# A change to a kernel

A Trainium2 kernel in raw Bass. Each change is traced through the code before it is run; then its result is given, and at the end why.

## The inputs

From the reference program:

~~~python
D_MODEL = 1024
BATCH = 1
SEQ = 1024
DEPTH = 2
DEC_BATCH = 8
DEC_SEQ = 8
PAST_LEN = 2048
PAGE_SIZE = 128
HEAD_DIM = 64
N_HEADS_A = 8
N_KV_A = 2
N_HEADS_B = 8
N_KV_B = 8
N_ATTN_HEADS = N_HEADS_A + N_HEADS_B
WINDOW_A = 128
DILATED_BRANCHES = ((128, 1), (512, 4), (2048, 16))
WINDOW_B = 2048
BLK = 128
POOL_WINDOWS = (2, 4, 8, 16)
N_POOL_GROUPS = 4
POOL_GROUP = D_MODEL // N_POOL_GROUPS
POOL_CTX = 15
D_FF = 4 * D_MODEL
N_ATTN_LAYERS = (DEPTH + 1) // 2
N_POOL_LAYERS = DEPTH // 2
RMS_EPS = 1e-6
NEG = -1e30
Q_A = N_HEADS_A * HEAD_DIM
Q_B = N_HEADS_B * HEAD_DIM
KV_A_W = N_KV_A * HEAD_DIM
KV_B_W = N_KV_B * HEAD_DIM
D_IN = Q_A + Q_B + 2 * KV_A_W + 2 * KV_B_W
D_MIX = Q_A + Q_B
kernel_name = "hybrid_swa_sink_dilated_pool_decoder_step"
_drawn_inputs = setup_inputs
def setup_inputs(seed: int = 0) -> dict:
    key = jax.random.key(seed)
    ks = jax.random.split(key, 16)
    nrm = jax.random.normal
    f32 = jnp.float32
    buf_a = min(WINDOW_A, PAST_LEN)
    buf_b = min(WINDOW_B, PAST_LEN)
    return {
        'x_prompt': nrm(ks[0], (BATCH, SEQ, D_MODEL), f32),
        'x_sample': nrm(ks[1], (DEC_BATCH, DEC_SEQ, D_MODEL), f32),
        'cache_a_k': nrm(ks[2], (N_ATTN_LAYERS, DEC_BATCH, buf_a, N_KV_A, HEAD_DIM), f32),
        'cache_a_v': nrm(ks[3], (N_ATTN_LAYERS, DEC_BATCH, buf_a, N_KV_A, HEAD_DIM), f32),
        'cache_b_k': nrm(ks[4], (N_ATTN_LAYERS, DEC_BATCH, buf_b, N_KV_B, HEAD_DIM), f32),
        'cache_b_v': nrm(ks[5], (N_ATTN_LAYERS, DEC_BATCH, buf_b, N_KV_B, HEAD_DIM), f32),
        'state_pool': nrm(ks[6], (N_POOL_LAYERS, DEC_BATCH, POOL_CTX, D_MODEL), f32),
        'norm_g': 1.0 + 0.05 * nrm(ks[7], (DEPTH, 4, D_MODEL), f32),
        'attn_w_in': nrm(ks[8], (N_ATTN_LAYERS, D_MODEL, D_IN), f32) * D_MODEL ** -0.5,
        'attn_w_out': nrm(ks[9], (N_ATTN_LAYERS, D_MIX, D_MODEL), f32) * D_MIX ** -0.5,
        'attn_sinks': 0.5 * nrm(ks[10], (N_ATTN_LAYERS, N_HEADS_A), f32),
        'pool_w': nrm(ks[11], (N_POOL_LAYERS, N_POOL_GROUPS, POOL_GROUP, POOL_GROUP), f32) * POOL_GROUP ** -0.5,
        'pool_scale': 1.0 + 0.1 * nrm(ks[12], (N_POOL_LAYERS, D_MODEL), f32),
        'mlp_w1': nrm(ks[13], (DEPTH, D_MODEL, D_FF), f32) * D_MODEL ** -0.5,
        'mlp_w2': nrm(ks[14], (DEPTH, D_FF, D_MODEL), f32) * D_FF ** -0.5,
    }
def setup_inputs(seed=0):
    import zlib
    import numpy as np
    out = dict(_drawn_inputs(seed))
    spreads = {}
    factors = {}
    for name, (base, spread) in spreads.items():
        noise = np.random.default_rng([zlib.crc32(name.encode()), seed]).standard_normal(out[name].shape)
        drawn = base * np.exp(spread * noise) if base else spread * noise
        out[name] = __import__('jax').numpy.asarray(drawn.astype(out[name].dtype))
    for name, factor in factors.items():
        out[name] = (out[name] * factor).astype(out[name].dtype)
    return out
~~~

## The kernel

This version passes the check below. Parts that the changes do not touch are left out, as marked.

~~~python
from contextlib import ExitStack
from dataclasses import dataclass, field
import numpy as np
import concourse.bass as bass
from concourse import mybir
F32 = mybir.dt.float32
F32R = mybir.dt.float32r
BF16 = mybir.dt.bfloat16
ALU = mybir.AluOpType
ACT = mybir.ActivationFunctionType
AX = mybir.AxisListType
P = 128
D = 1024
# ... lines 14 to 17 left out
NS = NB * NQ
TOK = SEQ + NS
PT = SEQ // P
NT = PT + 1
TOKEN_CHUNKS = ((0, 384), (384, 384), (768, 320))
HD = 64
# ... lines 24 to 34 left out
FAR = PAST - 512
FAR_TILES = FAR // 2 // P
NEAR_TILES = 512 // P
CT = FAR_TILES + NEAR_TILES
# ... lines 39 to 49 left out
def shape_constants():
# ... lines 51 to 54 left out
    rows = np.empty((CT, P), np.int64)
# ... lines 56 to 101 left out
class Core:
# ... lines 103 to 114 left out
    def at(self, name, offset, shape, dt=F32):
        return self.nc.alloc_sbuf_tensor_at(name, shape, dt, offset=offset)
    def sem(self, name):
        self.stage_sems.append(self.nc.alloc_semaphore(name=name))
        return self.stage_sems[-1]
# ... lines 120 to 127 left out
    def banks(self, first, n, width=512):
        return self.ps[:, first:first + n, :].rearrange("p a b -> p (a b)")[:, 0:n * 512 if width == 512 else width]
    def feature_banks(self, first):
        return self.banks(first, 2).rearrange("p (k c) -> p k c", k=KT)
# ... lines 132 to 151 left out
def root(core, pool, ms, rstd, shifted, ready, t):
    nc = core.nc
    col = slice(t, t + 1)
    nc.gpsimd.tensor_scalar(ms[:, col], ms[:, col], EPS, None, ALU.add).then_inc(shifted, 1)
    pool.wait_ge(shifted, t + 1)
    nc.gpsimd.tensor_tensor(rstd[:, col], ms[:, col], core.minus_half[:], ALU.pow).then_inc(ready, 1)
class PreNorm:
    def __init__(self, core, tag, gain, junk):
        self.gain, self.junk = gain, junk
        self.ms, self.rstd = core.stat(), core.stat()
        self.gain_in = core.sem(tag + "gain_in")
        self.squared = core.sem(tag + "squared")
        self.ms_shifted = core.sem(tag + "ms_shifted")
        self.rstd_ready = core.sem(tag + "rstd_ready")
        self.normed = core.sem(tag + "normed")
    def square(self, nc, act, x, t):
        if t >= 1:
            act.wait_ge(self.squared, t)
        nc.scalar.activation(self.junk, x, ACT.Square, scale=1.0 / 32,
                             accum_out=self.ms[:, t:t + 1]).then_inc(self.squared, 1)
    def root(self, core, pool, t):
        pool.wait_ge(self.squared, t + 1)
        root(core, pool, self.ms, self.rstd, self.ms_shifted, self.rstd_ready, t)
    def scale(self, nc, dve, x, out, t):
        if t == 0:
            dve.wait_ge(self.gain_in, 16)
        dve.wait_ge(self.rstd_ready, t + 1)
        nc.vector.scalar_tensor_tensor(out, x, self.rstd[:, t:t + 1], self.gain, ALU.mult, ALU.mult).then_inc(self.normed, 1)
class Turned:
# ... lines 181 to 188 left out
    def turn(self, core, pe, pre, t):
        pe.wait_ge(pre.normed, t + 1)
        n = len(self.ps)
        if t >= n:
            pe.wait_ge(self.lo_done, t - n + 1)
        for k in range(KT):
            last = core.nc.tensor.transpose(self.ps[t % n][:, k, :], self.xn[:, t % 2, k * P:(k + 1) * P],
                                            core.identity[:])
        last.then_inc(self.turned, 1)
    def take_hi(self, nc, act, t):
        act.wait_ge(self.turned, t + 1)
        c, new = new_columns(t)
        nc.scalar.activation(self.xT_hi[:, :, c], self.ps[t % len(self.ps)][:, :, new], ACT.Copy).then_inc(self.hi_done, 1)
    def take_lo(self, nc, dve, t):
        dve.wait_ge(self.hi_done, t + 1)
        c, new = new_columns(t)
        nc.vector.tensor_tensor(self.xT_lo[:, :, c], self.ps[t % len(self.ps)][:, :, new],
                                self.xT_hi[:, :, c].bitcast(F32), ALU.subtract).then_inc(self.lo_done, 1)
def in_project(core, x_src, gain, w_in, xT_hi, xT_lo, qT, kaT, kbT, v, outs):
# ... lines 208 to 212 left out
    with ExitStack() as mem:
# ... lines 214 to 235 left out
        def k_store(n, t):
            rows = slice(0, P) if t < PT else slice(P - NS, P)
# ... lines 238 to 250 left out
        with nc.Block() as block:
            @block.sync
            def _(sp):
                def load_x(t):
                    if t >= xs:
                        sp.wait_ge(pre.normed, t - xs + 1)
                    for rows, src in token_rows(*x_src, t):
                        sp.dma_start(x[rows, t % xs, :], src).then_inc(x_in[t % xs], 16)
                load_x(0)
                sp.dma_start(pre.gain, gain.partition_broadcast(P)).then_inc(pre.gain_in, 16)
# ... lines 261 to 285 left out
            def _(act):
# ... lines 287 to 293 left out
                def square(t):
                    act.wait_ge(x_in[t % xs], 16 * (t // xs + 1 + (t == PT)))
                    pre.square(nc, act, x[:, t % xs, :], t)
                def store_keys(i):
                    if (piece := k_store(*divmod(i, NT))) is not None:
                        dst, rows, cols = piece
                        act.wait_ge(kv_taken, i + 1)
                        act.dma_start(dst, k_rows[rows, i % ks, cols]).then_inc(k_stored[i % ks], 16)
# ... lines 302 to 391 left out
            def _(pe):
                def turn(i):
                    n = i // NT
                    pe.wait_ge(kv_taken, i + 1)
                    if i >= 2:
                        pe.wait_ge(kT_taken, i - 1)
                    for j in range(1 if n == 0 else 2):
                        last = nc.tensor.transpose(core.ps[:, i % 2, j * P:(j + 1) * P],
                                                   k_rows[:, i % ks, j * P:(j + 1) * P], core.identity[:])
                    last.then_inc(k_turned, 1)
# ... lines 402 to 449 left out
def cache_pair(cache, b, x):
    if x < FAR_TILES // 2:
        return cache[b].rearrange("(t m s e) c -> t m s (e c)", m=32, s=8, e=2)[x, :, 0:4, :]
    first = FAR + (x - FAR_TILES // 2) * 2 * P
    return cache[b, first:first + 2 * P, :].rearrange("(p e) c -> p (e c)", e=2)
def prompt_attention(core, qT, kaT, kbT, v, prompt_bias, sinks, keys):
# ... lines 456 to 460 left out
    with ExitStack() as mem:
# ... lines 462 to 565 left out
        with nc.Block() as block:
            @block.sync
            def _(sp):
                sp.dma_start(bias[:, 0:NH * WA], prompt_bias[:, 0:NH * WA]).then_inc(tables_in[0], 16)
                sp.dma_start(sink_b[:], sinks.partition_broadcast(P)).then_inc(tables_in[0], 16)
# ... lines 571 to 622 left out
            def _(dve):
                def take_outputs(u):
# ... lines 625 to 630 left out
                    nc.vector.tensor_tensor(qT[:, 4 * group:4 * group + 4, i * P:(i + 1) * P],
                                            core.ps[:, 6 + group, :].rearrange("p (j c) -> p j c", j=4),
                                            spread[:, x % 2, :].rearrange("p (j c) -> p j c", j=4), ALU.mult).then_inc(o_taken, 1)
                dve.wait_ge(tables_in[0], 32)
                nc.vector.tensor_scalar(neg_sink[:], sink_b[:], -1.0, None, ALU.mult).then_inc(sink_ready, 1)
                dve.wait_ge(sink_ready, 1)
                for step in range(STEPS + 1):
                    if step < U:
# ... lines 639 to 653 left out
                        nc.vector.tensor_tensor_reduce(probs[:, u % SB, 0:w], score_ps(u), table, -0.125, start,
                                                       ALU.add, ALU.min, least[:, i, d:d + 1]).then_inc(biased, 1)
# ... lines 656 to 673 left out
            def _(pe):
                def scores(u):
# ... lines 676 to 682 left out
                    for q, k in ((q_hi, k_hi), (q_hi, k_lo), (q_lo, k_hi)):
                        for c, kc, w in score_chunks(u):
                            for half in range(2):
                                rows = slice(half * HD, (half + 1) * HD)
# ... lines 687 to 691 left out
                def turn(n):
                    u, g, k = groups[n]
                    if n >= 2:
                        wait_for_copy(n - 2)
                    if is_spread(n):
                        i, j, _ = parts_of(u)
                        pe.wait_ge(rden_ready, u // NH + 1)
                        for p in range(4):
                            for half in range(2):
                                d = 2 * (j - 3 + p) + half
                                last = nc.tensor.matmul(core.ps[half * HD:(half + 1) * HD, 4 + n % 2, p * P:(p + 1) * P],
                                                        rden[:, i, d:d + 1].to_broadcast([P, HD]), core.identity[:],
                                                        start=True, stop=True)
                        last.then_inc(turned, 1)
                        return
                    if g == 0:
                        pe.wait_ge(exped, u + 2)
                    for half in range(2):
                        for t in range(k):
                            c = (half * k + t) * P
                            last = nc.tensor.transpose(core.ps[:, 4 + n % 2, c:c + P],
                                                       probs[:, (u + half) % SB, (g + t) * P:(g + t + 1) * P],
                                                       core.identity[:])
                    last.then_inc(turned, 1)
# ... lines 716 to 757 left out
def sample_attention(core, mem, qT, kaT, kbT, v, cache, sinks, bias_b, bias_a, keys):
# ... lines 759 to 808 left out
    PG = [(0, 4), (4, 4), (8, 3), (None, 2)]
# ... lines 810 to 815 left out
    at = {x: n for n, x in enumerate(order)}
# ... lines 817 to 822 left out
    def copy_entry(copy, n):
# ... lines 824 to 828 left out
        first, count = PG[x]
# ... lines 830 to 845 left out
    def sync(sp):
# ... lines 847 to 864 left out
        for h in range(NH):
            sp.dma_start(sink[h * NQ:(h + 1) * NQ, :],
                         sinks[h:h + 1].partition_broadcast(NQ)).then_inc(tables_in, 16)
# ... lines 868 to 902 left out
    def vector(dve):
# ... lines 904 to 909 left out
        def softmax(b):
# ... lines 911 to 917 left out
            nc.vector.tensor_tensor_reduce(pb[:, x, 0:W], score_b[:, 0:W], table_b[:, 0:W], 0.125, NEG,
                                           ALU.add, ALU.max, m_cache[:, b, 0:1]).then_inc(cache_biased, 1)
            nc.vector.tensor_tensor_reduce(pa[:, x, 0:P], score_a[:, 0:P], table_a[:, 0:P], 0.125, sink[:, 0:1],
                                           ALU.add, ALU.max, m_cache[0:HQ, b, 1:2]).then_inc(cache_biased, 1)
            dve.wait_ge(cache_biased, 2 * (b + 1))
            nc.vector.tensor_tensor_reduce(pb[:, x, own], score_b[:, W:W + NQ], table_b[:, W:W + NQ], 0.125,
                                           m_cache[:, b, 0:1], ALU.add, ALU.max, m[:, b, 0:1]).then_inc(biased, 1)
# ... lines 925 to 928 left out
            nc.vector.tensor_scalar(neg_m[:, b], m[:, b], -1.0, None, ALU.mult).then_inc(negated, 1)
        def normaliser(b):
            dve.wait_ge(exped, b + 1)
            nc.vector.tensor_tensor(den_sum[:, b], den[:, b, 0:2], den[:, b, 2:4], ALU.add).then_inc(den_ready, 1)
            dve.wait_ge(den_ready, 2 * b + 1)
            nc.vector.tensor_tensor(den_sum[0:HQ, b, 1:2], den_sum[0:HQ, b, 1:2], den[0:HQ, b, 4:5],
                                    ALU.add).then_inc(den_ready, 1)
            dve.wait_ge(den_ready, 2 * b + 2)
            nc.vector.reciprocal(rden[:, b], den_sum[:, b]).then_inc(rden_ready, 1)
        def o_copy(b):
# ... lines 939 to 943 left out
            nc.vector.tensor_scalar(o[0:HQ, P:2 * P], core.ps[0:HQ, 3, P:2 * P], rden[0:HQ, b, 1:2], None,
                                    ALU.mult).then_inc(o_copied, 1)
        def o_take(b):
            dve.wait_ge(o_turned, b + 1)
            for half in range(2):
                rows = slice(half * HD, (half + 1) * HD)
# ... lines 950 to 958 left out
        for half in range(2):
            rows = slice(half * HD, (half + 1) * HD)
# ... lines 961 to 985 left out
    def tensor(pe):
# ... lines 987 to 1021 left out
        def turn_probs(b):
            pe.wait_ge(exped, b + 1)
            for g, (first, count) in enumerate(PG):
                n = at["prob", b, g]
                bank_free(n)
                for x in range(count):
                    if first is None:
                        last = nc.tensor.transpose(core.ps[:, bank(n), x * HQ:(x + 1) * HQ],
                                                   pa[:, b % 2, x * P:(x + 1) * P], core.identity[0:HQ, 0:HQ])
                    else:
                        last = nc.tensor.transpose(core.ps[:, bank(n), x * P:(x + 1) * P],
                                                   pb[:, b % 2, (first + x) * P:(first + x + 1) * P],
# ... lines 1034 to 1068 left out
PLACES = [0, PT] + list(range(1, PT))
class Norm:
    def __init__(self, core, tag, gain, junk):
        self.gain, self.junk = gain, junk
        self.ms, self.rstd = core.stat(), core.stat()
        self.gain_in = core.sem(tag + "gain_in")
        self.squared = core.sem(tag + "squared")
# ... lines 1076 to 1085 stand in the diff
        root(core, pool, self.ms, self.rstd, self.ms_shifted, self.rstd_ready, q)
    def scale(self, nc, dve, x, out, q, rows=slice(0, P)):
        if q == 0:
            dve.wait_ge(self.gain_in, 16)
        dve.wait_ge(self.rstd_ready, q + 1)
        nc.vector.scalar_tensor_tensor(out, x, self.rstd[rows, q:q + 1], self.gain[rows], ALU.mult,
                                       ALU.mult).then_inc(self.scaled, 1)
class Residual:
# ... lines 1094 to 1098 left out
    def load(self, sp, src, q):
        for rows, piece in token_rows(*src, PLACES[q]):
            sp.dma_start(self.x(q)[rows, :], piece).then_inc(self.x_in[q % len(self.slots)], 16)
# ... lines 1102 to 1105 left out
class Mlp:
    PARTS = 2 * NT
    def __init__(self, core, tag, w1, w2, sb, xT_hi, xT_lo):
        self.core, self.nc = core, core.nc
# ... lines 1110 to 1118 left out
        self.squared = core.sem(tag + "squared")
# ... lines 1120 to 1135 left out
    def load(self, sp, b, n, ahead=0, first=False):
# ... lines 1137 to 1140 left out
        if not first:
# ... lines 1142 to 1150 left out
    def split_hi(self, act, b, n, ahead=0, first=False):
        m = 8 * ahead + n
        act.wait_ge(self.raw_in[n % 2], b * 64 + 16 * (m // 2 + 1))
        if n in (3, 4, 5, 6):
            if not first:
                act.wait_ge(self.part_ready, b * self.PARTS)
        elif not first:
            act.wait_ge(self.up_ready, b * 4 + (4 * ahead + (3 if n == 7 else n) - 1))
        self.nc.scalar.activation(self.split_into(n)[0], self.raw_view(n), ACT.Copy).then_inc(self.hi_done, 1)
    def hidden_hi(self, act, b, i, first=False):
# ... lines 1161 to 1164 left out
        for j, (c, w) in enumerate(TOKEN_CHUNKS):
            n = 3 * i + j
            if not (first and n < 2):
                act.wait_ge(self.squared, b * 12 + (n - 1))
# ... lines 1169 to 1171 left out
            nc.scalar.activation(sb.h_hi[:, i, c:c + w], sb.relu[:, n % 2, 0:w], ACT.Square).then_inc(self.square_hi, 1)
# ... lines 1173 to 1186 left out
        self.act_block(act, 0, first=True)
# ... lines 1188 to 1194 left out
    def hidden_lo(self, dve, b, i):
        nc, sb = self.nc, self.sb
        for j, (c, w) in enumerate(TOKEN_CHUNKS):
            n = 3 * i + j
            dve.wait_ge(self.relu_done, b * 12 + (n + 1))
            nc.vector.tensor_tensor(sb.square[:, n % 2, 0:w], sb.relu[:, n % 2, 0:w], sb.relu[:, n % 2, 0:w],
                                    ALU.mult).then_inc(self.squared, 1)
            dve.wait_ge(self.squared, b * 12 + (n + 1))
# ... lines 1203 to 1224 left out
    def add_part(self, dve, b, n):
        dve.wait_ge(self.part_ready, b * self.PARTS + (n + 1))
        part = self.y_part(n)
        self.nc.vector.tensor_tensor(part, part, self.core.ps[:, 6 + n % 2, :], ALU.add).then_inc(self.part_added, 1)
    def wait_tile_added(self, eng, tile):
        eng.wait_ge(self.part_added, (NBLK - 1) * self.PARTS + 2 * (DOWN_TILES.index(tile) + 1))
    def take_sample(self, dve):
        dve.wait_ge(self.summed, 1)
        self.nc.vector.tensor_copy(self.sb.y[P - NS:P, PT, :], self.core.banks(4, 2)[P - NS:P, :]).then_inc(
# ... lines 1234 to 1274 left out
    def down(self, pe, b, first=False):
# ... lines 1276 to 1304 left out
    def pe_blocks(self, pe):
        self.up(pe, 0, 1, first=True)
# ... lines 1307 to 1309 left out
        self.down(pe, 0, first=True)
# ... lines 1311 to 1318 left out
class TrunkMemory:
# ... lines 1320 to 1328 left out
    square: object = None
OUT_TILES = [0, 1, PT] + list(range(2, PT))
def trunk(core, sample, qT, qT_offset, xT_hi, xT_lo, ins, gains, tables, x_in, x1, x3, outs):
    nc = core.nc
    KB = 1024
    end = 2 * KT * TOK * 4
    XT_HI, XT_LO = core.base, core.base + end // 2
    W1 = core.base + end
    RAW = W1 + 16 * KB
    ROWS = RAW + 8 * KB
    HID = ROWS + 16 * KB
    W2 = HID + FFB * (TOK + NS + SEQ) * 4
    RS = W2 + 32 * KB
    Y = RS + 4 * 384 * 4
    sb = TrunkMemory()
    for s in range(2):
        sb.w1_hi.append(core.at(f"t_w1_hi{s}", W1 + s * 8 * KB, [P, KT, P], F32R))
        sb.w1_lo.append(core.at(f"t_w1_lo{s}", W1 + s * 8 * KB + 4 * KB, [P, KT, P], F32R))
    sb.raw = core.at("t_raw", RAW, [P, 2, D])
    sb.h_hi = core.at("t_h_hi", HID, [P, FFB, TOK + NS], F32R)
    sb.h_lo = core.at("t_h_lo", HID + FFB * (TOK + NS) * 4, [P, FFB, SEQ], F32R)
    sb.w2_hi = core.at("t_w2_hi", W2, [P, FFB, D], F32R)
    sb.w2_lo = core.at("t_w2_lo", W2 + 16 * KB, [P, FFB, D], F32R)
    sb.relu = core.at("t_relu", RS, [P, 2, 384])
    sb.square = core.at("t_square", RS + 2 * 384 * 4, [P, 2, 384])
    sb.y = y = core.at("t_y", Y, [P, NT, D])
    rows = core.at("t_rows", ROWS, [P, 4, D])
    more_rows = core.at("t_more_rows", XT_HI, [P, 2, D])
    before = core.at("t_before", XT_HI + 8 * KB, [NB * CTX, D])
    scale_b = core.at("t_pool_scale", XT_HI + 12 * KB, [P, D])
    band = core.at("t_band", XT_HI + 16 * KB, [P, 4, 3, P])
    own = core.at("t_own", XT_HI + 22 * KB, [P, 4, NS])
    ctx = core.at("t_ctx", XT_HI + 23 * KB, [NB * CTX, 4, NS])
    yT = core.at("t_yT", XT_LO, [P, KT, TOK])
# ... lines 1363 to 1368 stand in the diff
    o_lo = core.at("o_lo", qT_offset, [P, KT, TOK], F32R)
    wo_hi = core.at("wo_hi", HID, [P, KT, D], F32R)
    out_gains = core.at("out_gains", HID + 32 * KB, [P, 2, D])
    wo_lo = core.at("wo_lo", HID + 40 * KB, [P, KT, D], F32R)
    wo_raw = core.at("wo_raw", HID + 40 * KB, [P, KT, D])
    out_xn = core.at("out_xn", W1 + 8 * KB, [P, 2, D])
    y_sample = core.at("out_y_sample", Y, [P, D])
    out_junk = core.at("out_junk", Y + 4 * KB, [P, D], BF16)
    assert Y + 6 * KB <= qT_offset and HID + 72 * KB == Y
    slots = [rows[:, s, :] for s in range(4)] + [more_rows[:, s, :] for s in range(2)]
    m0 = Mlp(core, "m0_", ins["mlp_w1"][0], ins["mlp_w2"][0], sb, xT_hi, xT_lo)
    m1 = Mlp(core, "m1_", ins["mlp_w1"][1], ins["mlp_w2"][1], sb, xT_hi, xT_lo)
    junk_rows = core.at("t_junk", RS, [P, 2, D], BF16)
    junk = [junk_rows[:, s, :] for s in range(2)]
    post0 = Norm(core, "m0_post_", sb.raw[:, 0, :], junk[0])
    pre_pool = Norm(core, "pm_pre_", sb.raw[:, 1, :], junk[1])
    post_pool = Norm(core, "pm_post_", mix_gains[:, 0, :], junk[0])
    pre1 = Norm(core, "m1_pre_", mix_gains[:, 1, :], junk[1])
    post1 = Norm(core, "m1_post_", sb.raw[:, 0, :], junk[0])
# ... lines 1388 to 1406 left out
    x3_added = core.sem("x3_added")
# ... lines 1408 to 1410 left out
    scale_in = core.sem("pm_scale_in")
    weights_in = core.sem("pm_weights_in")
    weights_scaled = core.sem("pm_weights_scaled")
    band_in = core.sem("pm_band_in")
    tables_in = core.sem("pm_tables_in")
    state_copied = core.sem("pm_state_copied")
# ... lines 1417 to 1422 stand in the diff
    xT_lo_done = core.sem("m1_xT_lo_done")
    reach = max(POOL_W)
    ALL_PARTS = NBLK * Mlp.PARTS
    def rows_of(q):
        return slice(P - NS, P) if PLACES[q] == PT else slice(0, P)
    def pooled_ps(q):
# ... lines 1429 to 1436 stand in the diff
    turn_ps = core.feature_banks(2)
    W_OUT_ORDER = (3, 4, 5, 6, 7, 0, 1, 2)
    W_OUT_EARLY = 5
    def w_out_pieces(i):
        k = W_OUT_ORDER[i]
        if k >= KT // 2:
            return [(slice(0, P), ins["attn_w_out"][k * P:(k + 1) * P, :])]
        return [(slice(h * HD, (h + 1) * HD), ins["attn_w_out"][(k + 4 * h) * HD:(k + 4 * h + 1) * HD, :])
# ... lines 1445 to 1447 left out
    def out_rows(j):
        return slice(P - NS, P) if OUT_TILES[j] == PT else slice(0, P)
    def out_ps(j):
        return core.banks((4, 6, 0, 4, 6, 4, 6, 4, 6)[j], 2)
    def out_x(j):
        return rows[:, 2 + j % 2, :]
    def o_columns(j):
        t = OUT_TILES[j]
        return slice(t * P, (t + 1) * P) if t < PT else slice(SEQ, TOK)
    def o_slot(j):
        return (0, 1, None, 0, 1, 0, 1, 0, 1)[j]
    with nc.Block() as block:
        @block.sync
        def _(sp):
# ... lines 1462 to 1464 left out
            def load_x(j):
                if j >= 2:
                    sp.wait_ge(x1_stored[j % 2], 16 * (j // 2))
                    sp.wait_ge(out_pre.scaled, j - 1)
# ... lines 1469 to 1482 left out
            sp.dma_start(out_post.gain, gains[1].partition_broadcast(P)).then_inc(out_post.gain_in, 16)
            sp.dma_start(out_pre.gain, gains[2].partition_broadcast(P)).then_inc(out_pre.gain_in, 16)
            m0.load(sp, 0, 1, first=True)
            sp.wait_ge(out_ready, 3)
            m0.load(sp, 0, 0, first=True)
# ... lines 1488 to 1497 left out
            sp.dma_start(post0.gain, gains[3].partition_broadcast(P)).then_inc(post0.gain_in, 16)
            sp.dma_start(pre_pool.gain, gains[4].partition_broadcast(P)).then_inc(pre_pool.gain_in, 16)
            sp.wait_ge(m0.up_ready, NBLK * 4)
            res0.load(sp, x1, 4)
# ... lines 1502 to 1507 stand in the diff
            res0.load(sp, x1, 5)
            for b in range(NB):
                sp.dma_start(outs["sample_pool"][b, 0:CTX - NQ, :],
                             ins["state_pool"][b * CTX + NQ:(b + 1) * CTX, :]).then_inc(state_copied, 16)
            sp.wait_ge(pre_pool.scaled, 2)
# ... lines 1513 to 1523 left out
            sp.dma_start(post_pool.gain, gains[5].partition_broadcast(P)).then_inc(post_pool.gain_in, 16)
            sp.dma_start(pre1.gain, gains[6].partition_broadcast(P)).then_inc(pre1.gain_in, 16)
            sp.wait_ge(pre_pool.scaled, NT)
            m1.load(sp, 0, 0, first=True)
            m1.load(sp, 0, 1, first=True)
            sp.dma_start(outs["prompt_pool"], res0.x(NT - 1)[P - CTX:P, :]).then_inc(pool_stored, 16)
            for q in range(NT):
                sp.wait_ge(x3_added, q + 1)
                for r, piece in stored_rows(*x3, PLACES[q]):
                    sp.dma_start(piece, y[r, PLACES[q], :]).then_inc(x3_stored, 16)
            m1.loads(sp)
# ... lines 1535 to 1538 left out
            sp.wait_ge(m1.lo_done, NBLK * 8)
            sp.dma_start(post1.gain, gains[7].partition_broadcast(P)).then_inc(post1.gain_in, 16)
            sp.wait_ge(m1.up_ready, NBLK * 4)
# ... lines 1542 to 1545 left out
                for r, piece in stored_rows(outs["y_prompt"], outs["y_sample"], PLACES[q]):
                    sp.dma_start(piece, y[r, PLACES[q], :]).then_inc(out_stored, 16)
                if q + len(slots) < NT:
                    res1.load(sp, x3, q + len(slots))
            sp.wait_ge(state_copied, 16 * NB)
# ... lines 1551 to 1559 stand in the diff
            for j in range(3, NT):
                out_post.root(core, pool, j)
# ... lines 1562 to 1573 stand in the diff
            for q in (1, 2):
                pre_pool.root(core, pool, q)
# ... lines 1576 to 1589 stand in the diff
            for q in range(NT):
                post1.root(core, pool, q)
        @block.scalar
        def _(act):
            def square_y(m, post, q):
                m.wait_whole(act, q)
                post.square(nc, act, y[:, PLACES[q], :], q)
            def square_x2(q):
                act.wait_ge(x2_added, q + 1)
                pre_pool.square(nc, act, y[:, PLACES[q], :], q)
            def take_pooled(q):
                act.wait_ge(pooled, q + 1)
                c = columns(q)
                nc.scalar.activation(yT[:, :, c], pooled_ps(q)[:, :, 0:c.stop - c.start], ACT.Copy).then_inc(yT_ready, 1)
# ... lines 1604 to 1610 stand in the diff
                pre1.square(nc, act, y[r, PLACES[q], :], q, r)
            def take_hi(q):
                act.wait_ge(turned, q + 1)
                c, new = new_columns(PLACES[q])
                nc.scalar.activation(xT_hi[:, :, c], turned_ps(q)[:, :, new], ACT.Copy).then_inc(xT_hi_done, 1)
            def split_o(j):
                if o_slot(j) is None:
# ... lines 1618 to 1630 left out
            def square_out(j):
# ... lines 1632 to 1636 left out
                out_post.square(nc, act, out_ps(j)[r, :], j, r)
            def square_x1(j):
                r = out_rows(j)
                act.wait_ge(x1_added, j + 1)
                out_pre.square(nc, act, out_x(j)[r, :], j, r)
# ... lines 1642 to 1657 left out
            act.wait_ge(out_post.squared, 1)
            square_out(1)
            act.wait_ge(out_post.squared, 2)
# ... lines 1661 to 1664 left out
            act.wait_ge(out_pre.squared, 1)
            square_x1(1)
            act.wait_ge(out_pre.squared, 2)
# ... lines 1668 to 1670 left out
            act.wait_ge(out_post.squared, 3)
            square_x1(2)
            for j in range(3, NT):
                act.wait_ge(out_pre.squared, j)
# ... lines 1675 to 1678 left out
                act.wait_ge(out_post.squared, j + 1)
                square_x1(j)
                if j == 5:
                    m0.split_hi(act, 0, 0, first=True)
            take_out_hi(NT - 1)
            m0.split_hi(act, 0, 1, first=True)
            m0.act_blocks(act)
            for q in range(3):
                square_y(m0, post0, q)
            square_x2(0)
            square_y(m0, post0, 3)
            square_x2(1)
            square_x2(2)
            square_y(m0, post0, 4)
            square_x2(3)
# ... lines 1694 to 1719 stand in the diff
                    m1.split_hi(act, 0, 1, first=True)
            act.wait_ge(turned, NT)
            act.wait_ge(pre1.scaled, NT)
            m1.act_blocks(act)
            for q in range(NT):
                square_y(m1, post1, q)
        @block.vector
        def _(dve):
            def scale_y(post, q):
                yt = y[:, PLACES[q], :]
                post.scale(nc, dve, yt, yt, q)
            def add_x1(q):
                yt = y[:, PLACES[q], :]
                dve.wait_ge(post0.scaled, q + 1)
                res0.wait_loaded(dve, q)
                nc.vector.tensor_tensor(yt, yt, res0.x(q), ALU.add).then_inc(x2_added, 1)
# ... lines 1736 to 1742 stand in the diff
                    add_x1(0)
                elif n == 5:
                    scale_y(post0, 1)
                elif n == 6:
                    add_x1(1)
                    scale_y(post0, 2)
                elif n == 7:
                    pool_input(0)
                    add_x1(2)
                elif n == 8:
                    pool_input(1)
                    scale_y(post0, 3)
                elif n == 9:
                    add_x1(3)
                    pool_input(2)
                elif n >= 10 and n % 2 == 0:
# ... lines 1759 to 1774 stand in the diff
                    dve.wait_ge(turned, q - 2)
                pre1.scale(nc, dve, y[r, PLACES[q], :], xn[r, q % 3, :], q, r)
            def take_lo(q):
                dve.wait_ge(xT_hi_done, q + 1)
                c, new = new_columns(PLACES[q])
                nc.vector.tensor_tensor(xT_lo[:, :, c], turned_ps(q)[:, :, new], xT_hi[:, :, c].bitcast(F32),
                                        ALU.subtract).then_inc(xT_lo_done, 1)
            def add_x3(q):
                yt = y[:, PLACES[q], :]
                dve.wait_ge(post1.scaled, q + 1)
                res1.wait_loaded(dve, q)
                nc.vector.tensor_tensor(yt, yt, res1.x(q), ALU.add).then_inc(out_added, 1)
            def finish1(p):
                if p == 2:
                    scale_y(post1, 0)
                    m1.take_sample(dve)
                    add_x3(0)
                elif p == 3:
# ... lines 1793 to 1795 left out
                elif p >= 4:
                    scale_y(post1, p - 1)
                    add_x3(p - 1)
            def split_o(j):
                dve.wait_ge(o_hi_done, j + 1)
                x = qT[:, :, o_columns(j)]
                if o_slot(j) is None:
# ... lines 1803 to 1810 left out
            def add_y(j):
# ... lines 1812 to 1815 left out
                out_post.scale(nc, dve, out_ps(j)[r, :], yn, j, r)
                dve.wait_ge(out_post.scaled, j + 1)
                dve.wait_ge(out_x_in[j % 2], 16 * (j // 2 + 1))
                nc.vector.tensor_tensor(x, x, yn, ALU.add).then_inc(x1_added, 1)
            def mlp_input(j):
                r = out_rows(j)
                dve.wait_ge(x1_added, j + 1)
                out_pre.scale(nc, dve, out_x(j)[r, :], out_xn[r, j % 2, :], j, r)
# ... lines 1824 to 1869 left out
                m0.add_part(dve, 0, n)
            with dve.Fori(1, NBLK - 1) as b:
                m0.dve_block(dve, b)
            m0.dve_block(dve, NBLK - 1, last=True)
            for n in range(2 * NT + 4):
# ... lines 1875 to 1889 stand in the diff
                m1.split_lo(dve, 0, n)
            m1.hidden_lo(dve, 0, 1)
            m1.split_lo(dve, 0, 0, 1)
            m1.hidden_lo(dve, 0, 2)
            m1.split_lo(dve, 0, 1, 1)
            m1.hidden_lo(dve, 0, 3)
            dve.wait_ge(m1.y_zero, 1)
            for n in range(Mlp.PARTS):
                m1.add_part(dve, 0, n)
            with dve.Fori(1, NBLK - 1) as b:
                m1.dve_block(dve, b)
            m1.dve_block(dve, NBLK - 1, last=True)
            for p in range(NT):
                m1.add_part(dve, NBLK - 1, 2 * p)
                m1.add_part(dve, NBLK - 1, 2 * p + 1)
# ... lines 1905 to 1907 left out
        def _(pe):
            def pooling(q):
                t = PLACES[q]
                pe.wait_ge(pre_pool.scaled, q + 1)
                if q >= 2:
                    pe.wait_ge(yT_ready, q - 1)
# ... lines 1914 to 1919 left out
                for f in range(KT):
                    fc, g = slice(f * P, (f + 1) * P), f // 2
                    if t == 0:
                        parts = [(x[:, fc], band[:, g, 0, :])]
                    elif t < PT:
# ... lines 1925 to 1929 left out
                                              stop=(j == len(parts) - 1))
                op.then_inc(pooled, 1)
            def mix(q):
                pe.wait_ge(yT_ready, q + 1)
# ... lines 1934 to 1942 stand in the diff
                    for k in range(2):
                        op = nc.tensor.matmul(z_of(q)[r, g * 256:(g + 1) * 256], yT[:, 2 * g + k, columns(q)],
                                              pool_w[:, 2 * g + k, :], start=(k == 0), stop=(k == 1))
                op.then_inc(z_ready, 1)
            def turn(q):
                pe.wait_ge(pre1.scaled, q + 1)
                if q >= 1:
                    pe.wait_ge(xT_lo_done, q if q < 5 else q - 1)
                if q == 5:
                    pe.wait_ge(post_pool.scaled, NT - 1)
                r = rows_of(q)
                for k in range(KT):
                    op = nc.tensor.transpose(turned_ps(q)[:, k, r], xn[r, q % 3, k * P:(k + 1) * P], core.identity[r, r])
                op.then_inc(turned, 1)
# ... lines 1957 to 1962 stand in the diff
                    passes = ((o_sample[:, k, :], wo_hi[:, i]), (o_sample[:, k, :], wo_lo[:, wo_slot(i)]))
                else:
                    hi, lo = o_hi[:, o_slot(j), k, :], o_lo[:, k, o_columns(j)]
                    passes = ((hi, wo_hi[:, i]), (hi, wo_lo[:, wo_slot(i)]), (lo, wo_hi[:, i]))
# ... lines 1967 to 1978 left out
            def turn_out(j):
                pe.wait_ge(out_pre.scaled, j + 1)
# ... lines 1981 to 1993 left out
            for j in range(2, NT):
                pe.wait_ge(o_lo_done, j + 1)
                if j >= 3:
                    pe.wait_ge(out_post.scaled, (j - 3 if j < 5 else j - 2) + 1)
# ... lines 1998 to 2009 left out
            pe.wait_ge(out_lo_done, 7)
            m0.up_chunk(1)
            turn_out(NT - 1)
            pe.wait_ge(out_lo_done, NT)
# ... lines 2014 to 2031 stand in the diff
            pe.wait_ge(xT_lo_done, 4)
            m1.up_chunk(0, range(0, 4))
            turn(6)
            m1.up_chunk(0, range(4, KT))
            pe.wait_ge(xT_lo_done, 7)
            m1.up_chunk(1, range(0, 4))
            turn(7)
            turn(8)
            m1.up_chunk(1, range(4, KT))
            pe.wait_ge(xT_lo_done, NT)
            m1.up_chunk(2).then_inc(m1.up_ready, 1)
            pe.wait_ge(post_pool.scaled, NT)
            m1.pe_blocks(pe)
            m1.last_down(pe, lambda p: None)
def build(nc, ins, tables, outs, scratch):
    xp, xs = ins["x_prompt"], ins["x_sample"]
    gains = ins["norm_g"]
    x1, x3 = (scratch[n] for n in ("x1", "x3"))
    halves = lambda x: (x[0:SEQ, :], x[SEQ:TOK, :])
    with ExitStack() as ctx:
        core = Core(nc, ctx)
        start(core, tables)
        core.end_stage()
        with ExitStack() as attention:
            qT = core.sb("qT", [P, KT, TOK], F32, attention, side="right")
            qT_offset = nc.sbuf_top
            with ExitStack() as mem:
# ... lines 2059 to 2061 left out
                with ExitStack() as inner:
                    xT_hi, xT_lo = (core.sb(n, [P, KT, TOK], F32R, inner) for n in ("a_xT_hi", "a_xT_lo"))
                    in_project(core, (xp, xs), gains[0], ins["attn_w_in"], xT_hi, xT_lo, qT, kaT, kbT, v, outs)
# ... lines 2065 to 2074 left out
            trunk(core, sample, qT, qT_offset, xT_hi, xT_lo, ins, gains, tables, (xp, xs), halves(x1), halves(x3), outs)
            core.end_stage()
def kernel(**inputs):
# ... lines 2078 to 2080 left out
    shapes = {
        "x_prompt": (SEQ, D), "x_sample": (NS, D),
        "cache_a_k": (NB, P, P), "cache_a_v": (NB, P, P),
        "cache_b_k": (NB, PAST, NH * HD), "cache_b_v": (NB, PAST, NH * HD),
        "state_pool": (NB * CTX, D), "norm_g": (8, D), "attn_w_in": (D, 2304), "attn_w_out": (D, D),
        "attn_sinks": (NH,), "pool_w": (D, 256), "pool_scale": (D,),
        "mlp_w1": (2, D, DFF), "mlp_w2": (2, DFF, D),
    }
    arrays, ins, tables, outs, scratch = {}, {}, {}, {}, {}
    for name, shape in shapes.items():
        arrays[name] = np.ascontiguousarray(np.asarray(inputs[name]).reshape(shape))
        ins[name] = nc.dram_tensor(name, shape, F32, kind="ExternalInput").ap()
# ... lines 2093 to 2095 left out
    results = {
        "y_prompt": ((SEQ, D), (1, SEQ, D)), "y_sample": ((NS, D), (NB, NQ, D)),
# ... lines 2098 to 2111 left out
~~~

## The check

Each version is built for the chip and then run in the instruction-level simulator with its race detector on. The run must end, and the outputs must be finite and agree with the reference within bounds. A version can fail by a data race, a semaphore race, a deadlock, NaN or inf, wrong values, a read of memory that it has not written, or a refusal by the build. The simulator fills memory that was never written with NaN and refuses most reads of bytes that still belong to an earlier tile.

## Change 1, to the kernel above

~~~diff
--- before.py
+++ after.py
@@ -1076,10 +1076,10 @@
         self.ms_shifted = core.sem(tag + "ms_shifted")
         self.rstd_ready = core.sem(tag + "rstd_ready")
         self.scaled = core.sem(tag + "scaled")
-    def square(self, nc, act, x, q, rows=slice(0, P)):
+    def square(self, nc, act, x, q, rows=slice(0, P), junk=None):
         if q >= 1:
             act.wait_ge(self.squared, q)
-        nc.scalar.activation(self.junk[rows], x, ACT.Square, scale=1.0 / 32,
+        nc.scalar.activation((self.junk if junk is None else junk)[rows], x, ACT.Square, scale=1.0 / 32,
                              accum_out=self.ms[rows, q:q + 1]).then_inc(self.squared, 1)
     def root(self, core, pool, q):
         pool.wait_ge(self.squared, q + 1)
@@ -1363,6 +1363,9 @@
     pool_w = core.at("t_pool_w", W1 + 8 * KB, [P, KT, 256])
     zn = core.at("t_zn", W2, [P, 2, D])
     xn = core.at("t_xn", W2 + 8 * KB, [P, 3, D])
+    early_gain = core.at("t_early_gain", XT_HI + 24 * KB, [P, D])
+    early_zn = core.at("t_early_zn", XT_HI + 28 * KB, [P, D])
+    early_junk = core.at("t_early_junk", XT_HI + 32 * KB, [P, D], BF16)
     mix_gains = core.at("t_mix_gains", W2 + 20 * KB, [P, 2, D])
     o_hi = core.at("o_hi", ROWS, [P, 2, KT, P], F32R)
     o_sample = core.at("o_sample", RAW, [P, KT, P], F32R)
@@ -1417,6 +1420,7 @@
     pool_stored = core.sem("pm_pool_stored")
     pooled = core.sem("pm_pooled")
     yT_ready = core.sem("pm_yT_ready")
+    early_gain_in = core.sem("pm_early_gain_in")
     z_ready = core.sem("pm_z_ready")
     turned = core.sem("m1_turned")
     xT_hi_done = core.sem("m1_xT_hi_done")
@@ -1429,8 +1433,9 @@
         return core.feature_banks(2 * (q % 2))
     def turned_ps(q):
         return core.feature_banks(6 if q in (5, 7) else 2)
+    EARLY_Z = 3
     def z_of(q):
-        return core.banks(4 + 2 * (q % 2), 2)
+        return core.banks(4 if q < EARLY_Z else 4 + 2 * (q % 2), 2)
     def columns(q):
         t = PLACES[q]
         return slice(t * P, t * P + (P if t < PT else NS))
@@ -1502,6 +1507,7 @@
             sp.dma_start(band[:], tables["pool_band"].rearrange("p (g a c) -> p g a c", g=4, a=3)).then_inc(band_in, 16)
             sp.dma_start(pool_w[:], ins["pool_w"].rearrange("(k p) n -> p k n", p=P)).then_inc(weights_in, 16)
             sp.dma_start(scale_b[:], ins["pool_scale"].partition_broadcast(P)).then_inc(scale_in, 16)
+            sp.dma_start(early_gain[:], gains[5].partition_broadcast(P)).then_inc(early_gain_in, 16)
             sp.dma_start(own[:], tables["pool_own"].rearrange("p (g c) -> p g c", g=4)).then_inc(tables_in, 16)
             sp.dma_start(ctx[:], tables["pool_ctx"].rearrange("p (g c) -> p g c", g=4)).then_inc(tables_in, 16)
             sp.dma_start(before[:], ins["state_pool"]).then_inc(tables_in, 16)
@@ -1551,9 +1557,6 @@
             sp.wait_ge(out_stored, 16 * NT)
         @block.gpsimd
         def _(pool):
-            def scale_weights(k):
-                nc.gpsimd.tensor_tensor(pool_w[:, k::2, :], pool_w[:, k::2, :],
-                                        scale_b[:].rearrange("p (g c) -> p g c", g=4), ALU.mult).then_inc(weights_scaled, 1)
             sample.gpsimd(pool)
             for norm, j in ((out_post, 0), (out_post, 1), (out_pre, 0), (out_pre, 1), (out_post, 2), (out_pre, 2)):
                 norm.root(core, pool, j)
@@ -1562,12 +1565,7 @@
                 out_pre.root(core, pool, j)
             pool.wait_ge(out_ready, NT)
             nc.gpsimd.memset(y[:], 0.0).then_inc(m0.y_zero, 1)
-            post0.root(core, pool, 0)
-            pool.wait_ge(weights_in, 16)
-            pool.wait_ge(scale_in, 16)
-            scale_weights(0)
-            scale_weights(1)
-            for q in (1, 2):
+            for q in range(3):
                 post0.root(core, pool, q)
             pre_pool.root(core, pool, 0)
             post0.root(core, pool, 3)
@@ -1576,14 +1574,16 @@
             post0.root(core, pool, 4)
             pre_pool.root(core, pool, 3)
             for q in range(5, NT):
+                if q >= 6:
+                    post_pool.root(core, pool, q - 6)
                 post0.root(core, pool, q)
                 pre_pool.root(core, pool, q - 1)
             pre_pool.root(core, pool, NT - 1)
-            for q in range(NT):
+            for q in range(EARLY_Z):
+                pre1.root(core, pool, q)
+            for q in range(EARLY_Z, NT):
                 post_pool.root(core, pool, q)
-                if q >= 1:
-                    pre1.root(core, pool, q - 1)
-            pre1.root(core, pool, NT - 1)
+                pre1.root(core, pool, q)
             pool.wait_ge(x3_stored, 16 * NT)
             pool.wait_ge(pre1.scaled, NT)
             nc.gpsimd.memset(y[:], 0.0).then_inc(m1.y_zero, 1)
@@ -1604,7 +1604,7 @@
             def square_z(q):
                 act.wait_ge(z_ready, q + 1)
                 r = rows_of(q)
-                post_pool.square(nc, act, z_of(q)[r, :], q, r)
+                post_pool.square(nc, act, z_of(q)[r, :], q, r, early_junk if q < EARLY_Z else None)
             def square_x3(q):
                 act.wait_ge(x3_added, q + 1)
                 r = rows_of(q)
@@ -1694,26 +1694,30 @@
             for p in range(5, NT):
                 for q in {5: (0,), 6: (1, 2), 7: (3,), 8: (4,)}[p]:
                     take_pooled(q)
+                if p >= 6:
+                    square_z(p - 6)
                 square_y(m0, post0, p)
                 square_x2(p - 1)
             take_pooled(5)
             square_x2(NT - 1)
             act.wait_ge(post0.squared, NT)
-            square_z(0)
+            act.wait_ge(pre_pool.squared, NT)
             take_pooled(6)
-            square_z(1)
+            for q in range(EARLY_Z):
+                square_x3(q)
+            square_z(3)
             take_pooled(7)
-            act.wait_ge(pre_pool.squared, NT)
-            square_x3(0)
+            square_x3(3)
+            square_z(4)
             take_pooled(8)
-            for q in range(2, NT + 3):
+            for q in range(5, NT + 3):
                 if q < NT:
                     square_z(q)
                 if q <= NT:
                     square_x3(q - 1)
-                if q >= 3:
-                    take_hi(q - 3)
-                if q == 4:
+                for t in {5: (0,), 6: (1, 2)}.get(q, (q - 4,)) if q < NT else {9: (5,), 10: (6,), 11: (7, 8)}[q]:
+                    take_hi(t)
+                if q == 5:
                     m1.split_hi(act, 0, 0, first=True)
                 if q == NT:
                     act.wait_ge(z_ready, NT)
@@ -1736,7 +1740,9 @@
             def pool_input(q):
                 pre_pool.scale(nc, dve, y[:, PLACES[q], :], res0.x(q), q)
             def finish0(n):
-                if n == 3:
+                if n in (1, 2):
+                    scale_weights(n - 1)
+                elif n == 3:
                     m0.take_sample(dve)
                 elif n == 4:
                     scale_y(post0, 0)
@@ -1759,16 +1765,33 @@
                     if n // 2 <= NT:
                         scale_y(post0, n // 2 - 1)
                         add_x1(n // 2 - 1)
+                    if n // 2 in (6, 7, 8):
+                        add_z(n // 2 - 6)
                 elif n >= 10:
                     pool_input(n // 2 - 2)
             def add_z(q):
                 r = rows_of(q)
                 yt = y[r, PLACES[q], :]
-                if q >= 2:
+                normed = early_zn if q < EARLY_Z else zn[:, q % 2, :]
+                if q == 0:
+                    dve.wait_ge(early_gain_in, 16)
+                elif q < EARLY_Z:
+                    dve.wait_ge(x3_added, q)
+                elif q == EARLY_Z:
+                    dve.wait_ge(post_pool.gain_in, 16)
+                elif q >= EARLY_Z + 2:
                     dve.wait_ge(x3_added, q - 1)
-                post_pool.scale(nc, dve, z_of(q)[r, :], zn[r, q % 2, :], q, r)
+                gain = early_gain if q < EARLY_Z else post_pool.gain
+                dve.wait_ge(post_pool.rstd_ready, q + 1)
+                nc.vector.scalar_tensor_tensor(normed[r], z_of(q)[r, :], post_pool.rstd[r, q:q + 1], gain[r], ALU.mult,
+                                               ALU.mult).then_inc(post_pool.scaled, 1)
                 dve.wait_ge(post_pool.scaled, q + 1)
-                nc.vector.tensor_tensor(yt, yt, zn[r, q % 2, :], ALU.add).then_inc(x3_added, 1)
+                nc.vector.tensor_tensor(yt, yt, normed[r], ALU.add).then_inc(x3_added, 1)
+            def scale_weights(k):
+                dve.wait_ge(weights_in, 16)
+                dve.wait_ge(scale_in, 16)
+                nc.vector.tensor_tensor(pool_w[:, k::2, :], pool_w[:, k::2, :],
+                                        scale_b[:].rearrange("p (g c) -> p g c", g=4), ALU.mult).then_inc(weights_scaled, 1)
             def next_input(q):
                 r = rows_of(q)
                 if q >= 3:
@@ -1875,15 +1898,19 @@
                 if n < 2 * NT:
                     m0.add_part(dve, NBLK - 1, n)
                 finish0(n)
-            for q in range(NT + 3):
+            for q in range(EARLY_Z):
+                next_input(q)
+            add_z(3)
+            next_input(3)
+            for q in range(4, NT + 3):
                 if q < NT:
                     add_z(q)
-                if 1 <= q <= NT:
-                    next_input(q - 1)
-                if q >= 3:
-                    take_lo(q - 3)
-                if q == 4:
+                if q == 6:
                     m1.split_lo(dve, 0, 0)
+                for t in {4: (), 5: (0,), 6: (1, 2)}.get(q, (q - 4,)) if q < NT else {9: (5,), 10: (6,), 11: (7, 8)}[q]:
+                    take_lo(t)
+                if q < NT:
+                    next_input(q)
             m1.split_lo(dve, 0, 1)
             m1.hidden_lo(dve, 0, 0)
             for n in range(2, 8):
@@ -1934,9 +1961,11 @@
                 if q == 0:
                     pe.wait_ge(weights_scaled, 2)
                     pe.wait_ge(m0.sample_taken, 1)
-                if q == 1:
+                elif q < EARLY_Z:
+                    pe.wait_ge(post_pool.scaled, q)
+                elif q == EARLY_Z:
                     pe.wait_ge(m0.part_added, ALL_PARTS)
-                if q >= 2:
+                else:
                     pe.wait_ge(post_pool.scaled, q - 1)
                 r = rows_of(q)
                 for g in range(4):
@@ -1957,6 +1986,8 @@
             def during_down(p):
                 for q in {4: (0,), 5: (1, 2), 6: (3,), 7: (4,), 8: (5,)}.get(p, ()):
                     pooling(q)
+                if 5 <= p < 5 + EARLY_Z:
+                    mix(p - 5)
             def multiply(j, i):
                 k = W_OUT_ORDER[i]
                 if OUT_TILES[j] == PT:
@@ -2014,18 +2045,21 @@
             m0.up_chunk(2).then_inc(m0.up_ready, 1)
             m0.pe_blocks(pe)
             m0.last_down(pe, during_down)
-            mix(0)
             pooling(6)
-            mix(1)
+            mix(3)
             pooling(7)
-            mix(2)
+            mix(4)
             pooling(8)
-            mix(3)
+            mix(5)
+            pe.wait_ge(yT_ready, NT - 1)
+            turn(0)
+            mix(6)
+            turn(1)
+            turn(2)
+            mix(7)
             pe.wait_ge(yT_ready, NT)
-            mix(4)
-            for q in range(5, NT):
-                turn(q - 5)
-                mix(q)
+            turn(3)
+            mix(8)
             turn(4)
             turn(5)
             pe.wait_ge(m1.lo_done, 1)
~~~

### Trace

1. Hunks in order.
 - `Norm.square` gains a `junk` override.
 - New tiles: `early_gain` (XT_HI+24 KB, 4 KB), `early_zn` (+28 KB, 4 KB), `early_junk` (+32 KB, 2 KB).
 - New semaphore `early_gain_in`; `z_of(q)` uses banks 4-5 for q < 3, else 4-5 or 6-7 by parity.
 - SP adds the `early_gain` load.
 - Pool drops `scale_weights`; `post_pool.root` 0..2 move into the q = 6, 7, 8 trips, and the tail is regrouped.
 - Activation: `square_z` 0..2 run early with `early_junk`; the tail has a new order of `square_z`, `square_x3`, `take_hi`.
 - DVE: `finish0` gains `scale_weights` and `add_z` 0..2; `add_z` picks its buffers; the tail loop is reordered.
 - PE: `mix` waits change, `mix(0..2)` join `during_down`, and the tail of `mix`, `pooling`, `turn` is reordered.

2. Space. `xT_hi` is 8*1088*4 = 34816 bytes. `early_junk` ends at 32768+2048 = 34816, exactly where XT_LO and `yT` begin. `band` covers 16-22 KB, `own` 22-23, `ctx` 23-24, `early_gain` 24-28, `early_zn` 28-32. No overlap among them.

3. Does anything still use that region early? The `early_gain` load follows `sp.wait_ge(m0.up_ready, NBLK * 4)`, as the `band` load does, so m0's up reads are over. `take_hi(0)` later overwrites it. Activation has by then passed `square_x3(2)`, which waits `x3_added` 3, after the last read of `early_zn` and `early_gain`. `square_z(3)` waits `post_pool.squared` 3, which retires `early_junk`. Closed.

4. `scale_weights` on DVE: it waits `weights_in` 16 and `scale_in` 16. Two increments reach `weights_scaled`, matching `pe.wait_ge(weights_scaled, 2)`. Both inputs are SBUF from partition 0, legal for VectorE.

5. PSUM for z. `mix(0)` writes banks 4-5 after `sample_taken`. `mix(1)` and `mix(2)` wait `post_pool.scaled` 1 and 2, the last readers of the preceding z. `mix(3)` takes banks 6-7 after `part_added` ALL_PARTS. `mix(4)` waits scaled 3 (z 2 released) and `mix(5)` waits 4 (z 3 released). Down parts meanwhile use banks 6-7 only in `add_part`. These hold.

6. Does the early part stall? `add_z(0)` comes at n = 12, after `add_x1(5)`. It needs `post_pool.root(0)`, in Pool's q = 6 trip, which follows `pre_pool.root(4)`. That needs `square_x2(4)` and `x2_added` 5, given at n = 10. Activation's `square_z(0)` at p = 6 needs `mix(0)`, issued at `during_down(5)`. `mix(1)` at `during_down(6)` needs scaled 1 from n = 12, whose `add_part(12)` comes first. That is satisfiable if `during` is called after part 2p has been issued; the body of `last_down` is left out, so this stays unsettled.

7. Buffers of `add_z`: q = 1 waits `x3_added` 1 and q = 2 waits 2 before rewriting `early_zn`. q = 3 writes `zn` slot 1 and q = 4 slot 0, both fresh after the down. q = 5 waits `x3_added` 4, which frees slot 1. For q = 1 every operand starts at partition 64. Closed.

8. Now the tail, run by hand. PE: pooling 6, mix 3, pooling 7, mix 4, pooling 8, mix 5, wait `yT_ready` 8, turn 0, mix 6, turn 1, turn 2, mix 7, wait `yT_ready` 9, turn 3, mix 8.
 DVE: `next_input` 0, 1, 2; `add_z(3)`; `next_input(3)`; then q = 4: `add_z(4)`, no `take_lo`, `next_input(4)`; q = 5: `add_z(5)`, `take_lo(0)`, `next_input(5)`.

9. `next_input(3)`: `if q >= 3: dve.wait_ge(turned, q - 2)` asks turned 1. `turn(0)` needs `pre1.scaled` 1, given by `next_input(0)`. Before it, `mix(5)` needs scaled 4, given by `add_z(3)`, and `yT_ready` 8 needs `take_pooled(7)`, placed on Activation after `square_z(3)`. All lie ahead of `next_input(3)` or on other queues. It proceeds.

10. q = 4 on DVE. `add_z(4)` needs `mix(4)`, `square_z(4)` and `post_pool.root(4)`. Activation reaches `square_z(4)` after `square_x3(3)`, which needs `x3_added` 4, already given. Pool takes `pre1.root(3)` first, which is available too. `add_z(4)` completes and scaled becomes 5, so `mix(6)` can run (it waits q - 1 = 5).

11. Then `next_input(4)` waits turned >= 2, so it needs `turn(1)`. `turn(1)` carries `if q >= 1: pe.wait_ge(xT_lo_done, q if q < 5 else q - 1)`, thus `xT_lo_done` >= 1. Who gives that first increment? Only `take_lo`, ending in `.then_inc(xT_lo_done, 1)`. The DVE table is `{4: (), 5: (0,), 6: (1, 2)}`, so at q = 4 it yields nothing, and `take_lo(0)` is in the q = 5 trip, behind `next_input(4)` on the same engine.

12. Could another queue break this? `take_hi(0)` on Activation raises only `xT_hi_done`, and itself comes after `square_x3(4)`, fed by `add_z(4)`. It can finish, but the increment of `xT_lo_done` still stands behind DVE's blocked wait. No other printed line increments `turned` beyond `turn`. The cycle is DVE `next_input(4)` -> `turned` 2 -> PE `turn(1)` -> `xT_lo_done` 1 -> DVE `take_lo(0)`, later in DVE's own program.

13. Comparison with the earlier order: the old loop ran `take_lo(0)` in trip q = 3 and `next_input(4)` in trip q = 5, so the increment preceded the wait. The new tables put `take_lo(0)` one trip after the wait that needs it. The VectorE queue is strict FIFO by the Trainium skill's page on PSUM, so `take_lo(0)` cannot overtake.

14. Remaining places. `turn(0)` on banks 2-3 follows `yT_ready` 8, so `take_pooled(7)` has released them. `take_lo` over `yT` touches only columns already mixed. Neither adds an earlier fault.

15. The waits of step 11 depend on no timing and form a closed cycle on every schedule. The unseen call position in step 6 could at most stop the run earlier in the same manner. The forecast is a hang with DVE at `next_input(4)` and PE at `turn(1)`.

Verdict before the run: it deadlocks (chance of passing: 3 in 100).

### Result

The version deadlocked.

~~~text
DeadlockException: Deadlock detected!
simulate(): machine quiescent with 33 timeline(s) still parked — deadlock:
  core 0 I-12964: parked on SemWait { wait: SyncWait { sync_type: semaphore, id: 244, ant_name: Some("m1_xT_lo_done"), wait_mode: sem_ge_imm, wait_value: Some(1), wait_reg: None }, receive_overhead_ns: 29 }
  core 0 I-6161: parked on SemWait { wait: SyncWait { sync_type: semaphore, id: 227, ant_name: Some("x3_added"), wait_mode: sem_ge_imm, wait_value: Some(6), wait_reg: None }, receive_overhead_ns: 0 }
  core 0 I-6542: parked on SemWait { wait: SyncWait { sync_type: semaphore, id: 172, ant_name: Some("m1_pre_squared"), wait_mode: sem_ge_imm, wait_value: Some(6), wait_reg: None }, receive_overhead_ns: 35 }
[cut]
~~~

## Trying a fix

Step 11 found it: `m1_xT_lo_done` 1 is the wait of `turn(1)`; `m1_pre_squared` 6 and `x3_added` 6 await the blocked `add_z(5)`. The same table also puts `take_lo(1)` behind `next_input(5)`, so each take moves ahead of its wait.

~~~diff
--- before.py
+++ after.py
@@ -1908,5 +1908,5 @@
                 if q == 6:
                     m1.split_lo(dve, 0, 0)
-                for t in {4: (), 5: (0,), 6: (1, 2)}.get(q, (q - 4,)) if q < NT else {9: (5,), 10: (6,), 11: (7, 8)}[q]:
+                for t in (q - 4,) if q < NT else {9: (5,), 10: (6,), 11: (7, 8)}[q]:
                     take_lo(t)
                 if q < NT:
~~~

Before `next_input(q)`, `take_lo(q - 4)` now supplies the count that `turn(q - 3)` needs. `take_hi(0)` needs only `mix(5)` and `add_z(4)`; `take_hi(1)` needs `mix(6)` and `add_z(5)`, all earlier. Trips 6 to 8 also close. All nine takes remain once each and in order, and no space changes. The remaining risk is a race or a left-out wait that the deadlock hid in the later part of the tail. Chance of passing: 88 in 100.

The patched version passed the check.

The pass confirms that putting `take_lo(0)` and `take_lo(1)` one trip earlier clears the stall, and the check found no later fault behind it; the patched version was not run on a chip. It cures, and gives up no overlap that could have run: `next_input(4)` could never finish ahead of `take_lo(0)`, nor `next_input(5)` ahead of `take_lo(1)`. The early z work of the change stays. The forecast's "needs only" is false: `take_hi(0)` also needs `turn(0)`, with its `yT_ready` 8. Likewise `take_hi(1)` needs `turn(1)`, and through it `take_lo(0)`, which trip 4 now gives. And at q = 8 the count of `take_lo(4)` is one more than `turn(5)` needs, which is `xT_lo_done` 4, not 5.

## Why change 1 failed

A wait can be met only if its increment does not stand behind a wait, on the same in-order queue, that depends on it. That comes from the code plus the Trainium skill's PSUM page (VectorE queue strict FIFO). Before the change, the takes ran two trips ahead of the `next_input` that needed them. A chip would hang too (not run): the skill's page on debugging hangs names unsatisfiable semaphore waits as a cause.

The trace in hindsight. Steps 10 to 13 decided it, and they hold: the early stage and `add_z(4)` complete, and the tail stops at the place forecast.

Step 6 left open where `last_down` calls `during_down`, and step 5's account of the down banks also rests on that left-out body. The first run settles progress, since it got past all the early z work. The patched version leaves the early mixes unchanged and passes, so their order and their banks satisfied the check as well, though no run tested them alone.

To carry over. When a change reorders a software pipeline over several in-order queues, check for each wait that the increment it needs is not issued later on the waiting engine, following the chain through the other engines with the real trip numbers.
